# A change to a kernel

A Trainium2 kernel in raw Bass. Each change is traced through the code before it is run; then its result is given, and at the end why.

## The inputs

From the reference program:

~~~python
D_MODEL = 1024
BATCH = 1
SEQ = 512
DEPTH = 1
DILATED_GROUPS = ((128, 1), (512, 4), (2048, 16))
N_ATT_GROUPS = 3
ATT_HEADS_PER_GROUP = 4
ATT_HEAD_DIM = 128
ATT_WIDTH = N_ATT_GROUPS * ATT_HEADS_PER_GROUP * ATT_HEAD_DIM
ATT_OUT_WIDTH = ATT_HEADS_PER_GROUP * ATT_HEAD_DIM
ATT_Q_BLOCK = 128
ROPE_THETA = 500000.0
ROPE_DIMS = ATT_HEAD_DIM // 4
MLSTM_HEADS = 4
MLSTM_WIDTH = D_MODEL
MLSTM_HEAD_DIM = MLSTM_WIDTH // MLSTM_HEADS
MLSTM_CHUNK = 64
CONV_WIDTH = 4
D_FF = ((8 * D_MODEL // 3 + 127) // 128) * 128
RMS_EPS = 1e-6
COL_SIZES = (ATT_WIDTH, ATT_WIDTH, ATT_WIDTH, 2 * MLSTM_WIDTH, MLSTM_WIDTH, MLSTM_WIDTH,
             MLSTM_HEADS, MLSTM_HEADS, D_MODEL, D_MODEL)
IN_WIDTH = 3 * ATT_WIDTH + 4 * MLSTM_WIDTH + 2 * MLSTM_HEADS + 2 * D_MODEL
DEPTH_2 = 2
N_MIXERS = 2
N_HEADS = 16
HEAD_DIM = 64
N_KV_HEADS = 4
GROUP = N_HEADS // N_KV_HEADS
IDX_HEADS = 8
IDX_DIM = 64
TOPK_MAX = 256
Q_BLOCK = 128
ROPE_THETA_2 = 10000.0
CONV_WIDTH_2 = 3
def setup_inputs(seed=0):
    out = dict(first_inputs(seed))
    for name, value in second_inputs(seed + 1).items():
        if name != "x":
            out[name + "_2"] = value
    return out
def setup_inputs(seed=0):
    import zlib
    import numpy as np
    out = dict(_drawn_inputs(seed))
    spreads = {}
    factors = {'conv_b': 8.0,
     'mlstm_i_bias': 64.0,
     'ffn2_post_g': 3.201,
     'norm1_g_2': 6.359,
     'norm2_g_2': 8.0,
     'attn_q_norm_g_2': 8.0,
     'attn_k_norm_g_2': 8.0,
     'idx_k_ln_g_2': 8.0,
     'idx_k_ln_b_2': 8.0}
    for name, (base, spread) in spreads.items():
        noise = np.random.default_rng([zlib.crc32(name.encode()), seed]).standard_normal(out[name].shape)
        drawn = base * np.exp(spread * noise) if base else spread * noise
        out[name] = __import__('jax').numpy.asarray(drawn.astype(out[name].dtype))
    for name, factor in factors.items():
        out[name] = (out[name] * factor).astype(out[name].dtype)
    return out
~~~

## The kernel

This version passes the check below. Parts that the changes do not touch are left out, as marked.

~~~python
from contextlib import ExitStack
import numpy as np
import concourse.bass as bass
from concourse import mybir
F32 = mybir.dt.float32
F32R = mybir.dt.float32r
BF16 = mybir.dt.bfloat16
I32 = mybir.dt.int32
ALU = mybir.AluOpType
ACT = mybir.ActivationFunctionType
AX = mybir.AxisListType
P = 128
T = 512
D = 1024
DK = D // P
# ... lines 16 to 80 left out
    def tick(self, sem, *event, n=1):
        self.count[sem] += n
        if event:
            self.mark(sem, *event)
        return self.sems[sem], n
# ... lines 86 to 88 left out
    def at(self, *event):
        return ("pe", 1) if self.known is None else self.known[event]
# ... lines 91 to 95 left out
    def wait_ge(self, sem, value):
        if self.made.get(sem, 0) < value:
            self.made[sem] = value
            self.engine.wait_ge(self.sems[sem], value)
# ... lines 100 to 115 left out
    def bank(self):
        while True:
            for b in self.order:
                if not self.busy[b]:
                    self.busy[b] = True
                    self.order.remove(b)
                    self.order.append(b)
                    return b
            yield
    def leave(self, b):
        self.busy[b] = False
# ... lines 127 to 162 left out
        for which in range(2):
# ... lines 164 to 171 left out
    for n in range(DK):
        cols(w, 9736 + n * P)
        cols(A["w_mlstm_branch"][0], n * P)
    second(A["w_out"][0], DK, "W")
    swiglu(A["ffn2_w_gate"][0], A["ffn2_w_up"][0], A["ffn2_w_down"][0])
    w = A["attn_w_in_2"][0]
    cols(w, 2048, 72)
    for c0 in (1536, 1664, 1792, 1920, 1280, 1408, 1024, 1152):
        cols(w, c0)
    for c in range(8):
        cols(w, c * P)
    second(A["attn_w_out_2"][0], DK, "D")
    swiglu(A["ffn_w_gate_2"][0], A["ffn_w_up_2"][0], A["ffn_w_down_2"][0])
    w = A["conv_w_in_2"][0]
    for n in range(DK):
        for j in (1, 2, 0):
            cols(w, j * D + n * P)
    second(A["conv_w_out_2"][0], DK, "K")
    swiglu(A["ffn_w_gate_2"][1], A["ffn_w_up_2"][1], A["ffn_w_down_2"][1])
    return out
F1, MIX, BR1, BR2, WOUT, F2, DSA, DOUT, F3, CONV, COUT, F4, CHUNKS = (
    0, 66, 135, 151, 167, 175, 241, 258, 266, 332, 356, 364, 430)
ON_POOL = range(DSA + 5, DOUT + 2)
FLUSH = (list(range(F1 + 8, F1 + 40, 7)) + list(range(MIX + 6, BR1 + 1, 7)) + [BR1 + 9, BR2 + 2, BR2 + 9]
         + list(range(F2 + 3, F2 + 40, 7)))
ANGLES, SINES = F2 + 30, F2 + 42
NORMED = {1: 4.0, 2: 1.0, 3: 4.0}
GATED = {4: (0, 0), 5: (0, 1), 6: (1, 0), 7: (1, 1)}
SHIFTED = {3: (0, 0), 4: (0, 1), 5: (1, 0), 6: (1, 1)}
def raw_part(m, j):
    _, nk, n, _, _ = m["plan"][j]
    return m["RAWD"][:, j % NRAW, :, :] if n == 512 else m["RAW"][:, j % NRAW, 0:nk, 0:n]
def weight_part(m, part, j):
    _, nk, n, slot, _ = m["plan"][j]
    if n != 512:
        return m[part][:, slot, 0:nk, 0:n]
    if slot in range(NSPL):
        return m[part + "r"][:, slot, :, :]
    return m[part + slot[0]][:, slot[1], :, :]
def modulation(layer, c):
    row = {1: 0, 2: 1, 4: 2, 5: 3}.get(c // 2)
    return c % 2, None if row is None else 4 * layer + row
def vec(m, name, k=0):
    c = COL[name] + k
    return m["VT"][:, c:c + 1]
def shift_column(m, r, k):
    layer, j = SHIFTED[r]
    c = 48 * layer + 24 * j + k
    return m["MOD"][:, c:c + 1]
def pair(m, n):
    c = 4 * (n % 12)
    return m["SM"][:, c:c + 1], m["SM"][:, c + 2:c + 3]
BLOCKS = (0, 3, 2, 1)
PAIRS = ([(0, c) for c in range(4)] + [p for c in range(4) for p in ((3, c), (0, c + 4))]
         + [(3, c) for c in range(4, 8)] + [(tb, c) for tb in (2, 1) for c in range(8)])
OB = ((4, 7), (0, 1))
OUT_AT = (16, 20, 28, 36)
EARLY = 4
def rms_column(tb, c):
    return 32 * (c // 4) + 8 * tb + 2 * (c % 4)
def prob_part(m, p, e):
    W = (PAIRS[p][0] + 1) * P
# ... lines 234 to 239 stand in the diff
def total(m, tb, head):
    c = 16 * (tb % 2) + head
    return m["SM"][:, c:c + 1]
def tensor_program(pe, t, m):
    w, at, tick, behind = Waits(pe, t.sems), t.at, t.tick, Behind()
    PS, C, TS, SETS = m["PS"], m["C"], m["TS"], m["SETS"]
    ident, ones = C[:, C_ID:C_ID + P], C[:, C_ONE:C_ONE + P]
    plan, HH, HL = m["plan"], m["HH"], m["HL"]
    at_i = dict(chunk=0, side=0, avt=False, slow=False)
    free = {}
    def clear(b):
        if b in free:
            w.wait_ge(*at(*free[b]))
    def flush_due(i):
        if i in FLUSH:
            behind.work.append(ada_flush(FLUSH.index(i)))
    def ada_flush(a):
        for _ in range(4):
            yield
        b = yield from behind.bank()
        w.wait_ge(*at("ada sum", a))
        clear(b)
        if modulation(0, a % 12)[1] is None:
            for j in range(3):
                pe.matmul(PS[:, b, j:j + 1], m["ASUM"][:, j * P:(j + 1) * P], ones[:, 0:1], start=True, stop=True)
            pe.matmul(PS[:, b, 3:4], m["ASUM"][:, 3 * P:4 * P], ones[:, 0:1], start=True, stop=True).then_inc(
                *tick("pe", "ada read", a))
        else:
            pe.matmul(PS[0:1, b, :], ones[:, 0:1], m["ASUM"][:, :], start=True, stop=True).then_inc(*tick("pe", "ada read", a))
        free[b] = ("ada mod", a)
        behind.leave(b)
    def side_bank():
        at_i["side"] += 1
        return (at_i["side"] - 1) % 2
    def fm(x, b):
        hi, lo, name = x
        i = at_i["chunk"]
        at_i["chunk"] += 1
        nk, wh, wl = plan[i][1], weight_part(m, "WH", i), weight_part(m, "WL", i)
        w.wait_ge(*at("lo", i))
        clear(b)
        for k in range(nk):
            if name:
                w.wait_ge(*at(*name, k))
            pe.matmul(PS[:, b, :], wh[:, k, :], hi[:, k, :], start=k == 0, stop=False)
            pe.matmul(PS[:, b, :], wh[:, k, :], lo[:, k, :], start=False, stop=False)
            if k < nk - 1:
                pe.matmul(PS[:, b, :], wl[:, k, :], hi[:, k, :], start=False, stop=False)
            else:
                pe.matmul(PS[:, b, :], wl[:, k, :], hi[:, k, :], start=False, stop=True).then_inc(*tick("pe", "mm", i))
            if k % 2:
                behind.step()
        free[b] = ("ev", i)
        flush_due(i)
        return i
    def turn(r, tb):
        for h in range(2):
            b = tb + 4 * h
            w.wait_ge(*at("y", r, tb, h))
            clear(b)
            for j in range(3):
                pe.transpose(PS[:, b, j * P:(j + 1) * P], m["Y"][:, tb % 2, h, j * P:(j + 1) * P], ident)
            pe.transpose(PS[:, b, 3 * P:4 * P], m["Y"][:, tb % 2, h, 3 * P:4 * P], ident).then_inc(*tick("pe", "tr", r, tb, h))
            free[b] = ("H", r, tb, h)
    def head(r, banks):
        i0 = at_i["chunk"]
        at_i["chunk"] += len(banks)
        def part(c, t0, nt):
# ... lines 308 to 310 left out
            if t0 == 0:
                clear(b)
            for k in range(DK):
# ... lines 314 to 317 left out
                ins = pe.matmul(PS[0:n, b, cols], wl[:, k, :], HH[:, k, cols], start=False, stop=k == DK - 1)
                if t0 == 0 and r and c == 2 and k == 3:
                    turn(r, 3)
            if t0 + nt == 4:
                ins.then_inc(*tick("pe", "mm", i))
                free[b] = ("ev", i)
# ... lines 324 to 334 left out
    def down(r, x, nk):
# ... lines 336 to 339 left out
        def piece(e, tb, half):
# ... lines 341 to 343 left out
            if e == 0:
                clear(b)
# ... lines 346 to 348 left out
            for j in range(2):
# ... lines 350 to 354 left out
                ins = pe.matmul(PS[:, b, :], hi[:, k, ts], wl[:, j, :], start=False, stop=k == nk - 1)
            return ins
        for half in range(2):
            for e in range(n - 4 * half):
                for tb in range(4):
                    ins = piece(e, tb, half)
                    if e == n - 1:
                        ins.then_inc(*tick("pe", "f", r, 0, tb))
                    elif tb == 3:
                        ins.then_inc(*tick("pe", "mm", i0 + half * n + e))
            if half == 0:
                t.mark("pe", "mm", i0 + n - 1)
        for tb in range(4):
            for e in range(n - 4, n):
                ins = piece(e, tb, 1)
                if e == n - 1:
                    ins.then_inc(*tick("pe", "f", r, 1, tb))
                elif tb == 3:
                    ins.then_inc(*tick("pe", "mm", i0 + n + e))
# ... lines 374 to 378 left out
        for b in range(8):
            free.pop(b, None)
        for tb in range(2):
            for h in range(2):
                free[tb + 4 * h] = ("H", r, tb, h)
    def turn_vectors(g):
        c0, n = SIZES[g]
        w.wait_ge(*at("vs", g))
        clear(7)
        pe.transpose(PS[:, 7, c0:c0 + n], m["VS"][0:n, g, :], C[0:n, C_ID:C_ID + n]).then_inc(*tick("pe", "vt", g))
        free[7] = ("vec", g)
# ... lines 390 to 403 left out
    def later_vectors():
        for g in range(1, 4):
            w.wait_ge(*at("vs", g))
        for g in range(1, 4):
            c0, n = SIZES[g]
            ins = pe.transpose(PS[:, 7, c0:c0 + n], m["VS"][0:n, g, :], C[0:n, C_ID:C_ID + n])
        ins.then_inc(*tick("pe", "vt", 3))
        free[7] = ("vec", 3)
    ffn(0, 0, later_vectors)
    def gates():
        ig, em = TS[0:4, 0, :], TS[0:4, 8, :]
        for _ in range(18):
# ... lines 416 to 418 left out
        clear(b)
# ... lines 420 to 425 left out
        free[b] = ("avt",)
# ... lines 427 to 429 left out
        for _ in range(4):
            yield
        tok.append(i)
    def to_tokens(i, dst, tok):
        b = yield from behind.bank()
        w.wait_ge(*at("ev", i))
        clear(b)
        for tb in range(3):
            pe.transpose(PS[:, b, tb * P:(tb + 1) * P], dst[:, tb * P:(tb + 1) * P], ident)
        pe.transpose(PS[:, b, 3 * P:4 * P], dst[:, 3 * P:4 * P], ident).then_inc(*tick("pe", "tt", i))
        free[b] = ("tok", i)
# ... lines 441 to 452 left out
    def attention(hd, s, tok):
# ... lines 454 to 456 left out
        for tb in range(4):
            W, ts = (tb + 1) * P, slice(tb * P, (tb + 1) * P)
            for g in range(3):
                w.wait_ge(*at("rope", i0 + 3 * g))
                w.wait_ge(*at("rope", i0 + 3 * g + 1))
                clear(2 + g)
                ins = pe.matmul(PS[:, 2 + g, 0:W], SETS[:, s, 2 * g, ts], SETS[:, s, 2 * g + 1, 0:W], start=True, stop=True)
                free[2 + g] = ("sm", hd, tb)
            ins.then_inc(*tick("pe", "s", hd, tb))
# ... lines 466 to 469 left out
            while done < len(blocks):
# ... lines 471 to 473 left out
                clear(b)
                for j, (g, sb) in enumerate(part):
                    ins = pe.transpose(PS[:, b, j * P:(j + 1) * P], TS[:, g, sb * P:(sb + 1) * P], ident)
                ins.then_inc(*tick("pe", "pt", hd, tb, done))
                free[b] = ("pt read", hd, tb, done)
# ... lines 479 to 483 left out
                if done == 0:
                    clear(7)
                for j, (g, sb) in enumerate(part):
                    w.wait_ge(*at("tok", i0 + 3 * g + 2))
                    ins = pe.matmul(PS[:, 7, 0:P], SETS[:, s, 6 + g, sb * P:(sb + 1) * P], pt[:, j * P:(j + 1) * P],
                                    start=done + j == 0, stop=done + j == len(blocks) - 1)
                ins.then_inc(*tick("pe", "pv", hd, tb, done))
                done += len(part)
            free[7] = ("at", hd, tb)
    pts = [0]
    def conv(i, tok):
        for _ in range(3):
# ... lines 496 to 505 left out
    def mlstm(hd, s, tok):
# ... lines 507 to 511 left out
        clear(b)
        pe.matmul(PS[:, b, :], C[0:4, C_SEL + hd * P:C_SEL + (hd + 1) * P], TS[0:4, 7, :], start=True, stop=True).then_inc(
            *tick("pe", "sel", hd))
        free[b] = ("gap", hd, 3)
        behind.leave(b)
        yield
        for sb in range(4):
# ... lines 519 to 521 left out
            clear(z)
# ... lines 523 to 525 left out
            free[z] = ("mw", hd, sb, "read")
# ... lines 527 to 529 left out
        clear(b)
        for tb in range(4):
            for sb in range(tb + 1):
                w.wait_ge(*at("mw", hd, sb))
                ins = pe.matmul(PS[:, b, tb:tb + 1], TS[:, sb, tb * P:(tb + 1) * P], ones[:, 0:1], start=sb == 0, stop=sb == tb)
        ins.then_inc(*tick("pe", "md", hd))
        free[b] = ("dn", hd)
        behind.leave(b)
        for c in range(2):
            nb = (7, 4)[c]
            w.wait_ge(*at("tok", i0 + 4 + c))
            clear(nb)
            for sb in range(4):
                ns = slice(sb * P, T)
                ins = pe.matmul(PS[:, nb, ns], SETS[:, s, 4 + c, sb * P:(sb + 1) * P], TS[:, sb, ns], start=sb == 0, stop=sb == 3)
            ins.then_inc(*tick("pe", "mn", hd, c))
            free[nb] = ("hm", hd, c)
            yield
        for _ in range(2):
# ... lines 549 to 551 left out
        clear(b)
        for tb in range(3):
            pe.matmul(PS[:, b, tb:tb + 1], TS[:, 0, tb * P:(tb + 1) * P], ones[:, 0:1], start=True, stop=True)
        pe.matmul(PS[:, b, 3:4], TS[:, 0, 3 * P:4 * P], ones[:, 0:1], start=True, stop=True).then_inc(*tick("pe", "mc", hd))
        free[b] = ("mc read", hd)
# ... lines 557 to 561 left out
        clear(b)
        pe.matmul(PS[:, b, :], ones, TS[:, 4, :], start=True, stop=True).then_inc(*tick("pe", "mr", hd))
        free[b] = ("mrs", hd)
# ... lines 565 to 581 left out
        fm(h, side_bank())
        fm((m["ATH"], m["ATL"], ("AT",)), side_bank())
    behind.finish()
    for n in range(DK):
        fm(h, side_bank())
        fm((m["MLH"], m["MLL"], ("ML",)), side_bank())
    down(2, (m["MGH"], m["MGL"], ("MG",)), DK)
    ffn(1, 2)
    at_i["side"] = 2
    head(3, [4, 0, 1])
    B64 = C[:, C_B64:C_B64 + P]
    QT, KD, VV, QI, KI = m["QT"], m["KD"], m["VV"], m["QI"], m["KI"]
    xs = [TS[:, 0, :], TS[:, 1, :], m["ADA"][:, 0, :], m["ADA"][:, 1, :]]
    s2s = [TS[:, 2, :], m["S2"][:, :]]
    ring = dict(x=0, s2=0, s=0)
    held = [False] * 4
    known = set()
    def take_x():
        while held[ring["x"] % 4]:
            behind.step()
        j = ring["x"] % 4
        ring["x"] += 1
        held[j] = True
        return j
    def take_s2():
        ring["s2"] += 1
        return (ring["s2"] - 1) % 2
    def take_s():
        ring["s"] += 1
        return 2 + (ring["s"] - 1) % 3
    def rope(j, source, key, n=P):
        b = yield from behind.bank()
        w.wait_ge(*at(*source))
        clear(b)
        pe.matmul(PS[0:n, b, :], C[0:n, C_R2:C_R2 + n], xs[j][0:n, :], start=True, stop=True).then_inc(*tick("pe", "rot", *key))
        free[b] = ("turned", *key)
        yield
        behind.leave(b)
        yield
        held[j] = False
        known.add(key)
    def index_key(j):
        x, B = xs[j], B64[0:64, 0:64]
        b = yield from behind.bank()
        w.wait_ge(*at("ev", DSA))
        clear(b)
        pe.matmul(PS[0:64, b, :], B, x[0:64, :], start=True, stop=True).then_inc(*tick("pe", "ki mean"))
        free[b] = ("ki centred",)
        yield
        behind.leave(b)
        b = yield from behind.bank()
        clear(b)
        for tb in range(3):
            pe.transpose(PS[:, b, tb * 8:tb * 8 + 8], x[64:72, tb * P:(tb + 1) * P], C[64:72, C_ID + 64:C_ID + 72])
        pe.transpose(PS[:, b, 24:32], x[64:72, 3 * P:4 * P], C[64:72, C_ID + 64:C_ID + 72]).then_inc(*tick("pe", "wi t"))
        free[b] = ("wi",)
        behind.leave(b)
        known.add("wi")
        yield
        s2 = s2s[take_s2()]
        for _ in range(2):
            yield
# ... lines 644 to 654 stand in the diff
        while not {("qi", 0), ("qi", 1), ("qi", 2), ("qi", 3), "wi", "ki2"} <= known:
            yield
        for tb in BLOCKS[1:]:
            W, ts = (tb + 1) * P, slice(tb * P, (tb + 1) * P)
            for hh in range(9):
                if hh < 8:
                    b, r = take_s(), slice(64 * (hh % 2), 64 * (hh % 2) + 64)
                    w.wait_ge(*at("roped", "qi", hh // 2))
                    w.wait_ge(*at("ki twice"))
                    clear(b)
                    pe.matmul(PS[:, b, 0:W], QI[r, hh // 2, ts], KI[r, 0:W], start=True, stop=True).then_inc(
                        *tick("pe", "is", tb, hh))
                    free[b] = ("rel", tb, hh)
                if hh > 0:
                    yield
    def q_tile(c, j):
        s2 = s2s[take_s2()]
        yield
        w.wait_ge(*at("s2", "q", c))
        if c % 4 == 0:
            clear(7)
        for tb in range(4):
            o = rms_column(tb, c)
            ins = pe.matmul(PS[:, 7, o:o + 2], s2[:, tb * P:(tb + 1) * P], B64[:, 0:P:64], start=True, stop=True)
        ins.then_inc(*tick("pe", "rq", c))
        free[7] = ("rq read", c // 4)
        yield from rope(j, ("copied", "q", c), ("q", c))
    def k_tile(c, j):
        s2 = s2s[take_s2()]
        yield
# ... lines 685 to 696 stand in the diff
        b = yield from behind.bank()
        w.wait_ge(*at("copied", "v", c))
        clear(b)
        x = xs[j]
        for tb in range(3):
            pe.transpose(PS[:, b, tb * P:(tb + 1) * P], x[:, tb * P:(tb + 1) * P], ident)
        pe.transpose(PS[:, b, 3 * P:4 * P], x[:, 3 * P:4 * P], ident).then_inc(*tick("pe", "v t", c))
        free[b] = ("vv", c)
        behind.leave(b)
        held[j] = False
    pairs = PAIRS
    ON, MK, IB = m["F16"], m["MK"], m["IDB"]
    def scores(p):
        tb, c = pairs[p]
        W = (tb + 1) * P
        w.wait_ge(*at("roped", "q", c))
        w.wait_ge(*at("kd", c // 2))
        for e in range(2):
            r = slice(64 * e, 64 * e + 64)
            clear(2 + e)
            pe.matmul(PS[:, 2 + e, 0:W], QT[r, c, tb * P:(tb + 1) * P], KD[r, c // 2, 0:W], start=True, stop=False)
        w.wait_ge(*at("mask", tb))
        w.wait_ge(*at("ident"))
        for e in range(2):
            pe.matmul(PS[:, 2 + e, 0:W], IB[:, :], MK[:, tb, 0:W], start=False, stop=True).then_inc(*tick("pe", "qk", p, e))
            free[2 + e] = ("scored", p, e)
    def turned(p):
        tb, c = pairs[p]
        for e in range(2):
            pr = prob_part(m, p, e)[0]
            w.wait_ge(*at("exp", p, e))
            clear(5 + e)
            for sb in range(tb + 1):
                ins = pe.transpose(PS[:, 5 + e, sb * P:(sb + 1) * P], pr[:, sb * P:(sb + 1) * P], ident)
            ins.then_inc(*tick("pe", "turned p", p, e))
            free[5 + e] = ("prob read", p, e)
    def values(p):
        tb, c = pairs[p]
        b = OB[tb % 2][c // 4]
        if c % 4 == 0:
            clear(b)
        for e in range(2):
            o, g, pt = 64 * (2 * (c % 4) + e), c // 2, prob_part(m, p, e)[1]
            w.wait_ge(*at("prob read", p, e))
            w.wait_ge(*at("vv", g // 2))
            for sb in range(tb + 1):
                ins = pe.matmul(PS[:, b, o:o + 64], pt[:, sb * P:(sb + 1) * P],
                                m["VV"][:, sb, g * 64:(g + 1) * 64], start=sb == 0, stop=sb == tb)
            ins.then_inc(*tick("pe", "values", p, e))
    def out_turned(tb):
        for h in range(2):
            b = OB[tb % 2][h]
            w.wait_ge(*at("on", tb, h))
            for j in range(3):
                pe.transpose(PS[:, b, j * P:(j + 1) * P], ON[:, 4 + 2 * (tb % 2) + h, j * P:(j + 1) * P], ident)
            pe.transpose(PS[:, b, 3 * P:4 * P], ON[:, 4 + 2 * (tb % 2) + h, 3 * P:4 * P], ident).then_inc(
                *tick("pe", "out turned", tb, h))
            free[b] = ("o", tb, h)
    def early():
        while ("q", 3) not in known:
            yield
        yield
        for n in range(EARLY + 2):
            if n > 1:
                values(n - 2)
            if 0 < n <= EARLY:
                b = yield from behind.bank()
                clear(b)
                for e in range(2):
                    w.wait_ge(*at("exp", n - 1, e))
                    ins = pe.transpose(PS[:, b, e * P:(e + 1) * P], prob_part(m, n - 1, e)[0], ident)
                ins.then_inc(*tick("pe", "turned p", n - 1))
                for e in range(2):
                    t.mark("pe", "turned p", n - 1, e)
                free[b] = ("prob read", n - 1, 1)
# ... lines 772 to 818 left out
def scalar_program(a, t, m):
    w, at, tick, here, behind = Waits(a, t.sems), t.at, t.tick, t.here, Behind()
    PS, C, TS, SETS, NB, Y = m["PS"], m["C"], m["TS"], m["SETS"], m["NB"], m["Y"]
    X, HH, F16, SM = m["X"], m["HH"], m["F16"], m["SM"]
    eps, plan = C[:, C_EPS:C_EPS + 1], m["plan"]
    at_i = dict(chunk=0, side=0, split=0, avt=False, slow=False)
    def act(out, of, func, *event, **k):
        return a.activation(out, of, func, **k).then_inc(*tick("act", *event))
# ... lines 827 to 830 left out
        for _ in range(4):
# ... lines 832 to 856 left out
        for _ in range(plan[i][1] // 2):
# ... lines 858 to 868 left out
    def square_x(r, tb):
# ... lines 870 to 874 left out
        act(col(20 + tb), col(16 + tb), ACT.Sqrt, "xstd", r, tb, bias=eps, scale=1.0 / D)
    def square_f(r, tb):
# ... lines 877 to 880 left out
        w.wait_ge(*at("fs bias", r))
        w.wait_ge(*here("act"))
        act(col(12 + tb), col(8 + tb), ACT.Sqrt, "fstd", r, tb, bias=col(4 + tb), scale=NORMED[r] / D)
    def high_turned(r, tb):
        ts = slice(tb * P, (tb + 1) * P)
        for h in range(2):
# ... lines 887 to 891 left out
            for j in range(4):
                k, event = 4 * h + j, ("H", r, tb, h, "hi") if j == 3 else ()
                if r:
                    act(HH[:, k, ts], ps[:, j, :], ACT.Identity, *event, bias=shift_column(m, r, k))
                else:
                    act(HH[:, k, ts], ps[:, j, :], ACT.Copy, *event, scale=vec(m, "ffn1_pre_g", k))
    def down(r, nk):
# ... lines 899 to 906 left out
        a.activation(col(24), eps, ACT.Sqrt).then_inc(*tick("act"))
# ... lines 908 to 919 left out
        for tb in range(2):
# ... lines 921 to 949 left out
    a.activation(col(24), eps, ACT.Sqrt).then_inc(*tick("act"))
# ... lines 951 to 964 left out
    def gates():
# ... lines 966 to 971 left out
        act(nz, nz, ACT.Exp, scale=-1.0)
        w.wait_ge(*here("act"))
        act(nz, nz, ACT.Ln, "nz", bias=C[0:4, C_ONE:C_ONE + 1])
        for _ in range(10):
            yield
        w.wait_ge(*at("em in"))
        act(em, em, ACT.Exp, "em", scale=-1.0)
        for _ in range(6):
# ... lines 980 to 993 left out
        for _ in range(3):
# ... lines 995 to 1023 left out
    def attention(hd, s, tok):
        while len(tok) < 9:
            yield
        for tb in range(4):
# ... lines 1028 to 1033 left out
            act(pr, pr, ACT.Exp, "ex", hd, tb, bias=mx, accum_out=l)
# ... lines 1035 to 1055 left out
        for _ in range(3):
# ... lines 1057 to 1082 left out
    def mlstm(hd, s, tok):
        while len(tok) < 8 or not at_i["avt"]:
            yield
        ms, ml = SM[:, 72:76], [TS[:, 5, :], TS[:, 6, :]]
        b = yield from behind.bank()
        behind.leave(b)
        for sb in range(4):
            w.wait_ge(*at("gap", hd, sb))
            act(TS[:, sb, sb * P:T], TS[:, sb, sb * P:T], ACT.Exp, "gate", hd, sb, scale=-1.0)
# ... lines 1092 to 1102 left out
        for _ in range(2):
# ... lines 1104 to 1107 left out
        act(ms, ms, ACT.Sqrt, "ms std", hd, bias=eps, scale=1.0 / 256.0)
# ... lines 1109 to 1138 left out
            w.wait_ge(*at("ev", BR1 + 2 * (n - 3) + 1))
        act(first[n % 3], PS[:, b, :], ACT.Sigmoid, "ev", i)
        fm(), side_bank()
    behind.finish()
    for n in range(DK):
        i, b = fm(), side_bank()
        w.wait_ge(*at("mm", i))
        w.wait_ge(*at("ML", 7))
        if n > 3:
            w.wait_ge(*at("MG", n - 4))
        act(TS[:, n % 4, :], PS[:, b, :], ACT.Sigmoid, "ev", i)
        fm(), side_bank()
        w.wait_ge(*at("mg", n))
        act(m["MGH"][:, n, :], TS[:, n % 4, :], ACT.Copy, "MG", "hi", n)
    down(2, DK)
    ffn(1, 2)
    at_i["side"] = 2
    head()
    xs = [TS[:, 0, :], TS[:, 1, :], m["ADA"][:, 0, :], m["ADA"][:, 1, :]]
    s2s = [TS[:, 2, :], m["S2"][:, :]]
    ring = dict(x=0, s2=0, s=0)
    held, held_by, s2_by = [False] * 4, [None] * 4, [None] * 2
    known = set()
    def take_x(key):
        while held[ring["x"] % 4]:
            behind.step()
        j = ring["x"] % 4
        ring["x"] += 1
        held[j] = True
        if held_by[j]:
            w.wait_ge(*at(*held_by[j]))
        held_by[j] = key
        return j
    def take_s2(key):
        j = ring["s2"] % 2
        ring["s2"] += 1
        if s2_by[j]:
            w.wait_ge(*at(*s2_by[j]))
        s2_by[j] = key
        return s2s[j]
    def take_s():
        ring["s"] += 1
        return 2 + (ring["s"] - 1) % 3
    def rope(j, key):
        b = yield from behind.bank()
        yield
        behind.leave(b)
        yield
        held[j] = False
        known.add(key)
    def index_key(j):
        b = yield from behind.bank()
        yield
        behind.leave(b)
        b = yield from behind.bank()
        behind.leave(b)
        known.add("wi")
        yield
        s2 = take_s2(("ki n",))[0:64, :]
        w.wait_ge(*at("ki centred"))
        act(s2, xs[j][0:64, :], ACT.Square, "ki sq")
        for _ in range(2):
# ... lines 1201 to 1210 stand in the diff
        while not {("qi", 0), ("qi", 1), ("qi", 2), ("qi", 3), "wi", "ki2"} <= known:
            yield
        rel, last = 0, None
        for tb in BLOCKS[1:]:
            W = (tb + 1) * P
            for hh in range(9):
                if hh < 8:
                    b = take_s()
                    w.wait_ge(*at("is", tb, hh))
                    if rel > 1:
                        w.wait_ge(*at("idx", tb if hh > 1 else last, (hh - 2) % 8))
                    act(TS[:, 5 + rel % 2, 0:W], PS[:, b, 0:W], ACT.Relu, "rel", tb, hh)
                    rel += 1
                if hh > 0:
                    yield
            last = tb
    def q_tile(c, j, i, b):
        s2 = take_s2(("rq", c))
        w.wait_ge(*at("copied", "q", c))
        act(s2, PS[:, b, :], ACT.Square, "s2", "q", c)
        t.mark("act", "ev", i)
        yield
        yield from rope(j, ("q", c))
    def k_tile(c, j, i, b):
        s2 = take_s2(("k n", c))
        w.wait_ge(*at("copied", "k", c))
        act(s2, PS[:, b, :], ACT.Square, "s2", "k", c)
        t.mark("act", "ev", i)
        yield
# ... lines 1240 to 1249 stand in the diff
            yield
        for e in range(2):
            src = m["KT"][64 * e:64 * e + 64, c, :]
            w.wait_ge(*at("roped", "k", c))
            act(m["KD"][0:64, 2 * c + e, :], src, ACT.Copy)
            act(m["KD"][64:128, 2 * c + e, :], src, ACT.Copy, "kd", 2 * c + e)
    def v_tile(c, j):
        b = yield from behind.bank()
        w.wait_ge(*at("v t", c))
        act(m["VV"][:, :, c * P:(c + 1) * P], PS[:, b, :].rearrange("p (t n) -> p t n", t=4), ACT.Copy, "vv", c)
        behind.leave(b)
        held[j] = False
    def copied(i, b, key, turned, n=P, scale=1.0):
        j = take_x(turned)
        w.wait_ge(*at("mm", i))
        act(xs[j][0:n], PS[0:n, b, :], ACT.Copy, "copied", *key, scale=scale)
        return j
    pairs = PAIRS
    def roots(half):
        w.wait_ge(*at("rq", 4 * half + 3))
        cols = slice(32 * half, 32 * half + 32)
        act(m["RQ"][:, cols], PS[:, 7, cols], ACT.Sqrt, "rq read", half, bias=eps, scale=1.0 / 64.0)
    def probs(p):
        tb, c = pairs[p]
        for e in range(2):
            pr = prob_part(m, p, e)[0]
            w.wait_ge(*at("scored", p, e))
            act(pr, pr, ACT.Exp, "exp", p, e, bias=least(m, p, e), scale=-1.0, accum_out=total(m, tb, 2 * c + e))
    def turned(p):
        W = (pairs[p][0] + 1) * P
        for e in range(2):
            w.wait_ge(*at("turned p", p, e))
            if p > 1:
                w.wait_ge(*at("values", p - 2, e))
            act(prob_part(m, p, e)[1], PS[:, 5 + e, 0:W], ACT.Copy, "prob read", p, e)
    def out_turned(tb):
        for h in range(2):
            w.wait_ge(*at("out turned", tb, h))
            act(m["OH"][:, 4 * h:4 * h + 4, tb * P:(tb + 1) * P],
                PS[:, OB[tb % 2][h], :].rearrange("p (k t) -> p k t", t=P), ACT.Copy, "o hi", tb, h)
    def early():
        yield
        roots(0)
        while ("q", 3) not in known:
            yield
        yield
        for n in range(EARLY + 2):
            if 0 < n <= EARLY:
                b = yield from behind.bank()
                w.wait_ge(*at("turned p", n - 1))
                act(m["PTE"][:, 2 * n - 2:2 * n, :], PS[:, b, 0:2 * P].rearrange("p (e t) -> p e t", e=2), ACT.Copy,
                    "prob read", n - 1, 1)
                t.mark("act", "prob read", n - 1, 0)
            yield
            if 0 < n <= EARLY:
                behind.leave(b)
            if n < EARLY:
                probs(n)
            yield
        known.add("early")
    w.wait_ge(*at("ada sum", 23))
    w.wait_ge(*at("ada read", 23))
    j = copied(DSA, 4, ("ki",), ("roped", "ki"), 72)
# ... lines 1313 to 1315 left out
    act(m["IDB"][:, :], C[:, C_ID:C_ID + P], ACT.Copy, "ident")
# ... lines 1317 to 1365 left out
def vector_program(v, t, m):
    w, at, tick, here, behind = Waits(v, t.sems), t.at, t.tick, t.here, Behind()
    PS, C, TS, SETS, NB, Y, GP, GN = (m[n] for n in ("PS", "C", "TS", "SETS", "NB", "Y", "GP", "GN"))
    X, HH, HL, F16, SM, VT, MOD, AVT = (m[n] for n in ("X", "HH", "HL", "F16", "SM", "VT", "MOD", "AVT"))
    ident, plan = C[:, C_ID:C_ID + P], m["plan"]
    at_i = dict(chunk=0, side=0, split=0, avt=False, slow=False)
    def tt(out, x, y, op, *event):
        return v.tensor_tensor(out, x, y, op).then_inc(*tick("dve", *event))
    def ts(out, x, s1, s2, op0, op1, *event):
        return v.tensor_scalar(out, x, s1, s2, op0, op1).then_inc(*tick("dve", *event))
# ... lines 1376 to 1381 left out
    def recip(out, x, *event):
        return v.reciprocal(out, x).then_inc(*tick("dve", *event))
    def done():
        w.wait_ge(*here("dve"))
# ... lines 1386 to 1389 left out
        for _ in range(4):
# ... lines 1391 to 1414 left out
        for _ in range(plan[i][1] // 2):
# ... lines 1416 to 1446 left out
    def first_half(r):
        tiles(r)
        w.wait_ge(*at("gp", r))
        if r in NORMED:
            w.wait_ge(*at("fs", r, 0, 3))
            ts(NB[:, 4:8], NB[:, 0:4], NORMED[r] / D, NORMED[r] * EPS, ALU.mult, ALU.add, "fs bias", r)
        done()
        for tb in range(4):
# ... lines 1455 to 1460 left out
    def add(r, tb):
        if r in NORMED:
# ... lines 1463 to 1465 left out
            recip(col(12 + tb), col(12 + tb))
# ... lines 1467 to 1474 left out
    def norm(r, tb):
        w.wait_ge(*at("xstd", r, tb))
        recip(col(20 + tb), col(20 + tb))
# ... lines 1478 to 1519 left out
        for tb in range(2):
# ... lines 1521 to 1610 left out
        for _ in range(4):
# ... lines 1612 to 1616 left out
        for _ in range(4):
# ... lines 1618 to 1627 left out
        for _ in range(9):
# ... lines 1629 to 1638 left out
        for _ in range(3):
# ... lines 1640 to 1664 left out
    def attention(hd, s, tok):
        while len(tok) < 9:
            yield
        for tb in range(4):
# ... lines 1669 to 1685 left out
            recip(l, l)
# ... lines 1687 to 1710 left out
        for _ in range(3):
# ... lines 1712 to 1714 left out
        for which in range(2):
# ... lines 1716 to 1721 left out
    def mlstm(hd, s, tok):
# ... lines 1723 to 1725 left out
        dn, ms = SM[:, 64:68], SM[:, 72:76]
# ... lines 1727 to 1751 left out
        recip(dn, dn)
# ... lines 1753 to 1757 left out
        for _ in range(2):
# ... lines 1759 to 1766 left out
        w.wait_ge(*at("ms std", hd))
        recip(ms, ms)
# ... lines 1769 to 1771 left out
        for tb in range(3):
            ts1(TS[:, 4, tb * P:(tb + 1) * P], ident, ms[:, tb:tb + 1], ALU.mult)
        ts1(TS[:, 4, 3 * P:4 * P], ident, ms[:, 3:4], ALU.mult, "mdg", hd)
# ... lines 1775 to 1803 left out
        i, _ = side_fm()
# ... lines 1805 to 1809 left out
    for n in range(DK):
        ap = TS[:, n % 4, :]
        i, _ = side_fm()
        i2, b = side_fm()
        w.wait_ge(*at("ev", i))
        w.wait_ge(*at("mm", i2))
        tt(ap, ap, PS[:, b, :], ALU.mult, "ev", i2)
        done()
        tt(ap, ap, T1[:, n, :], ALU.add, "mg", n)
        low_part(m["MGL"][:, n, :], ap, m["MGH"][:, n, :], ("MG", "hi", n), "MG", n)
    down(2, DK)
    ffn(1, 2)
    sinT = m["SIN"]
    at_i["side"] = 2
    head()
    QT, QI, KI, KT = m["QT"], m["QI"], m["KI"], m["KT"]
    MASK, WI, M8 = m["MK"], m["WI"], m["M8"]
    xs = [TS[:, 0, :], TS[:, 1, :], m["ADA"][:, 0, :], m["ADA"][:, 1, :]]
    s2s = [TS[:, 2, :], m["S2"][:, :]]
    ring = dict(x=0, s2=0, r=0, s=0)
    held = [False] * 4
    known = set()
    def take_x():
        while held[ring["x"] % 4]:
            behind.step()
        j = ring["x"] % 4
        ring["x"] += 1
        held[j] = True
        return j
    def take_s2():
        ring["s2"] += 1
        return s2s[(ring["s2"] - 1) % 2]
    def take_s():
        ring["s"] += 1
        return 2 + (ring["s"] - 1) % 3
    def rope(j, dst, key, n=P):
        b = yield from behind.bank()
        yield
        ap = TS[0:n, 3 + ring["r"] % 2, :]
        ring["r"] += 1
        w.wait_ge(*at("rot", *key))
        w.wait_ge(*at("cs2"))
        done()
        tt(ap, PS[0:n, b, :], sinT[0:n], ALU.mult, "turned", *key)
        behind.leave(b)
        yield
        w.wait_ge(*at("by cos", *key))
        done()
        tt(dst, dst, ap, ALU.add, "roped", *key)
        held[j] = False
        known.add(key)
    def index_key(j):
        xw = xs[j]
        x = xw[0:64, :]
        b = yield from behind.bank()
        yield
        w.wait_ge(*at("ki mean"))
        stt(x, PS[0:64, b, :], -1.0 / 64.0, x, ALU.mult, ALU.add, "ki centred")
        behind.leave(b)
        b = yield from behind.bank()
        w.wait_ge(*at("wi t"))
        ts1(WI[:, :], PS[:, b, 0:32], float(8 ** -0.5 * 64 ** -0.5), ALU.mult, "wi")
# ... lines 1872 to 1890 stand in the diff
        known.add("ki2")
    tri = C[:, C_TRI:C_TRI + P]
    GT, EQ = TS[:, 8, :], TS[:, 7, :]
    def score_room(tb):
        return m["SC%d" % tb][:, 0:(tb + 1) * P]
    def indexer():
        while not {("qi", 0), ("qi", 1), ("qi", 2), ("qi", 3), "wi", "ki2"} <= known:
            yield
        ts1(MASK[:, 0, 0:P], tri, MASKED, ALU.max, "mask", 0)
        rel = 0
        for tb in BLOCKS[1:]:
            W, sc = (tb + 1) * P, score_room(tb)
            for hh in range(9):
                if hh < 8:
                    take_s()
                if hh > 0:
                    ap, wi = TS[:, 5 + rel % 2, 0:W], WI[:, tb * 8 + hh - 1:tb * 8 + hh]
                    rel += 1
                    w.wait_ge(*at("rel", tb, hh - 1))
                    done()
                    if hh == 1:
                        ts1(sc, ap, wi, ALU.mult, "idx", tb, 0)
                    else:
                        stt(sc, ap, wi, sc, ALU.mult, ALU.add, "idx", tb, hh - 1)
                    yield
            done()
            tt(sc[:, W - P:W], sc[:, W - P:W], tri, ALU.add)
            known.add(("idx", tb))
    def choose():
        for tb in BLOCKS[1:]:
            W, sc = (tb + 1) * P, score_room(tb)
            wk, src = m["SCW"][:, 0:W], sc
            for n in range(16):
                done()
                v.max(M8[:, :], src).then_inc(*tick("dve"))
                if n < 15:
                    done()
                    v.match_replace(wk, M8[:, :], src, -3.4e38).then_inc(*tick("dve"))
                    src = wk
                yield
            cnt, need = SM[:, 44 + 4 * tb:45 + 4 * tb], SM[:, 46 + 4 * tb:47 + 4 * tb]
            thr, gt, eq = M8[:, 7:8], GT[:, 0:W], EQ[:, 0:W]
            done()
            v.tensor_scalar(gt, sc, thr, None, ALU.is_gt, ALU.add, accum_out=cnt).then_inc(*tick("dve"))
            done()
            ts(need, cnt, -1.0, 128.0, ALU.mult, ALU.add)
            ts1(eq, sc, thr, ALU.is_equal)
            done()
            v.tensor_tensor_scan(wk, eq, eq, 0.0, ALU.add, ALU.bypass).then_inc(*tick("dve"))
            done()
            stt(eq, wk, need, eq, ALU.is_le, ALU.mult)
            done()
            tt(gt, gt, eq, ALU.add)
            done()
            ts(MASK[:, tb, 0:W], gt, -1.0, -MASKED, ALU.add, ALU.mult, "mask", tb)
            known.add(("mask", tb))
            yield
    def rounds():
        while ("idx", BLOCKS[1]) not in known:
            yield
        while ("idx", BLOCKS[2]) not in known:
            next(choice)
            yield
            yield
        while True:
            for n in range(4):
                if n < 3 or ("mask", BLOCKS[1]) in known:
                    next(choice)
                yield
    choice = choose()
    def q_tile(c, j):
        take_s2()
# ... lines 1963 to 1979 stand in the diff
        b = yield from behind.bank()
        behind.leave(b)
        held[j] = False
    pairs = PAIRS
    def roots(half):
        cols = m["RQ"][:, 32 * half:32 * half + 32]
        w.wait_ge(*at("rq read", half))
        recip(cols, cols)
        done()
        ts1(cols, cols, -0.125, ALU.mult, "rq done", half)
    def probs(p):
        tb, c = pairs[p]
        W = (tb + 1) * P
        w.wait_ge(*at("rq done", c // 4))
        for e in range(2):
            col_ = rms_column(tb, c) + e
            w.wait_ge(*at("qk", p, e))
            if p > 3:
                w.wait_ge(*at("turned p", p - 4, e))
            v.tensor_scalar(prob_part(m, p, e)[0], PS[:, 2 + e, 0:W], m["RQ"][:, col_:col_ + 1], None, ALU.mult, ALU.min,
                            accum_out=least(m, p, e)).then_inc(*tick("dve", "scored", p, e))
    def by_tokens(tb):
        l = SM[:, 16 * (tb % 2):16 * (tb % 2) + 16]
        place = BLOCKS.index(tb)
        w.wait_ge(*at("values", PAIRS.index((tb, 7)), 1))
        if place > 1:
            w.wait_ge(*at("out turned", BLOCKS[place - 2], 1))
        recip(l, l)
        done()
        for h in range(2):
            tt(F16[:, 4 + 2 * (tb % 2) + h, :].rearrange("p (a d) -> p a d", d=64),
               PS[:, OB[tb % 2][h], :].rearrange("p (a d) -> p a d", d=64),
               l[:, 8 * h:8 * h + 8].unsqueeze(2).to_broadcast([P, 8, 64]), ALU.mult, "on", tb, h)
    def out_low(tb):
        for h in range(2):
            low_part(m["OL"][:, 4 * h:4 * h + 4, tb * P:(tb + 1) * P],
                     PS[:, OB[tb % 2][h], :].rearrange("p (k t) -> p k t", t=P),
                     m["OH"][:, 4 * h:4 * h + 4, tb * P:(tb + 1) * P], ("o hi", tb, h), "o", tb, h)
    def early():
        yield
        roots(0)
        while ("q", 3) not in known:
            yield
        yield
        for n in range(EARLY + 2):
            if 0 < n <= EARLY:
                b = yield from behind.bank()
            if n < EARLY:
                probs(n)
            yield
            if 0 < n <= EARLY:
                behind.leave(b)
            yield
        known.add("early")
    j = take_x()
    first_qi = take_x()
    behind.work.append(index_key(j))
    for c in range(4):
        if c > 1:
            side_fm()
        j = take_x() if c else first_qi
        behind.work.append(rope(j, QI[:, c, :], ("qi", c)))
# ... lines 2042 to 2069 left out
        for _ in range(2):
# ... lines 2071 to 2097 left out
def pool_program(g, t, m):
    w, at, tick, here, behind = Waits(g, t.sems), t.at, t.tick, t.here, Behind()
    TS, A, VS, ADA, ASUM, CA = m["TS"], m["A"], m["VS"], m["ADA"], m["ASUM"], m["CA"]
    at_i = dict(loaded=0)
    def tt(out, x, y, op, *event):
        return g.tensor_tensor(out, x, y, op).then_inc(*tick("pool", *event))
# ... lines 2104 to 2158 left out
    g.dma_start(m["POSI"][:, :], A["positions_2"][0:1, :].to_broadcast([P, T])).then_inc(*tick("pos", "pos", n=16))
# ... lines 2160 to 2162 left out
    xs = [TS[:, 0, :], TS[:, 1, :], ADA[:, 0, :], ADA[:, 1, :]]
# ... lines 2164 to 2178 left out
        for _ in range(plan[i][1] // 2):
# ... lines 2180 to 2187 left out
    def rope(j, dst, source, key, n=P):
        w.wait_ge(*at(*source))
        w.wait_ge(*at("cs2"))
        tt(dst, xs[j][0:n], cosT[0:n], ALU.mult, "by cos", *key)
# ... lines 2192 to 2197 left out
    def index_key(j):
# ... lines 2199 to 2204 left out
        for _ in range(2):
# ... lines 2206 to 2208 left out
        for _ in range(3):
            yield
        yield from rope(j, m["KI"][0:64, :], ("ki n",), ("ki",), 64)
# ... lines 2212 to 2214 left out
    def k_tile(c, j):
# ... lines 2216 to 2220 left out
        for _ in range(5):
            yield
        yield from rope(j, m["KT"][:, c, :], ("k n", c), ("k", c))
# ... lines 2224 to 2262 left out
def sync_program(sp, t, m):
    w, at, tick = Waits(sp, t.sems), t.at, t.tick
    A, VS, RAW, plan = m["A"], m["VS"], m["RAW"], m["plan"]
    def load(j):
        pieces, nk, n, _, _ = plan[j]
# ... lines 2268 to 2274 left out
    def all_tokens(name, r, out, row):
        sp.dma_start(out.rearrange("p h n -> p (h n)"), row.to_broadcast([P, D])).then_inc(*tick(name, name, r, n=16))
# ... lines 2277 to 2342 left out
    for tb in range(4):
        store("x half", tb, 0)
    for tb in range(3):
# ... lines 2346 to 2348 left out
def build(nc, A, out, cst, cs_tab, fm_tab):
    with ExitStack() as ctx:
        base = 16512
        top = [base]
        def at(name, shape, dt, off):
            return nc.alloc_sbuf_tensor_at(name, shape, dt, offset=off)
# ... lines 2355 to 2396 left out
        over("KT", [P, 2, T], F32, 51584)
# ... lines 2398 to 2428 left out
        mem["SM"] = new("SM", [P, 80])
# ... lines 2430 to 2433 left out
        mem["PS"] = ctx.enter_context(nc.psum_tensor("PS", [P, 8, 512], F32))
# ... lines 2435 to 2485 left out
~~~

## The check

Each version is built for the chip and then run in the instruction-level simulator with its race detector on. The run must end, and the outputs must be finite and agree with the reference within bounds. A version can fail by a data race, a semaphore race, a deadlock, NaN or inf, wrong values, a read of memory that it has not written, or a refusal by the build. The simulator fills memory that was never written with NaN and refuses most reads of bytes that still belong to an earlier tile. The race detector takes semaphore waits and drains, with what follows from them, as order. Queue order serves between TensorE's matmuls and transposes, except in the row-tile case below; on another engine it does not order a compute instruction's write after an earlier compute instruction's read, whatever the distance. It also counts as data races, when nothing orders them, two engines on one PSUM bank and 32-partition quadrant, reads included; two matmuls from different row tiles of one tiling mode into one bank and quadrant; and two Pool instructions in which different Q7 cores both read or both write the same 16 partitions, the cores being counted from each operand's start partition. A wait on an engine's compute instruction covers its earlier compute instructions. Most reads of SBUF or PSUM bytes last written under another tensor's name are refused, padding included.

## Change 1, to the kernel above

~~~diff
--- before.py
+++ after.py
@@ -234,6 +234,8 @@
     if p < EARLY:
         return m["PRE"][:, 2 * p + e, :], m["PTE"][:, 2 * p + e, :]
     return m["F17"][:, (2 * p + e) % 8, 0:W], m["F16"][:, (2 * p + e) % 4, 0:W]
+def key_rms(m, c):
+    return m["SM"][:, 60 + 8 * c:60 + 8 * c + (8, 8, 4)[c]]
 def least(m, p, e):
     c = 32 + (2 * p + e) % 12
     return m["SM"][:, c:c + 1]
@@ -644,11 +646,24 @@
         b = yield from behind.bank()
         w.wait_ge(*at("ki sq"))
         clear(b)
-        pe.matmul(PS[0:64, b, :], B, s2[0:64, :], start=True, stop=True).then_inc(*tick("pe", "ki var"))
+        for tb in range(4):
+            ins = pe.matmul(PS[:, b, tb:tb + 1], s2[0:64, tb * P:(tb + 1) * P], B64[0:64, 0:1], start=True, stop=True)
+        ins.then_inc(*tick("pe", "ki var"))
         free[b] = ("ki std",)
         behind.leave(b)
-        for _ in range(3):
-            yield
+        yield
+        yield
+        b = yield from behind.bank()
+        w.wait_ge(*at("ki root"))
+        clear(b)
+        rms = key_rms(m, 2)
+        for tb in range(4):
+            ins = pe.matmul(PS[0:64, b, tb * P:(tb + 1) * P], rms[:, tb:tb + 1].to_broadcast([P, 64]), ident, start=True, stop=True)
+        ins.then_inc(*tick("pe", "ki rms"))
+        free[b] = ("ki scaled",)
+        yield
+        behind.leave(b)
+        yield
         yield from rope(j, ("ki n",), ("ki",), 64)
         known.add("ki2")
     def indexer():
@@ -685,12 +700,26 @@
         b = yield from behind.bank()
         w.wait_ge(*at("s2", "k", c))
         clear(b)
-        pe.matmul(PS[:, b, :], B64, s2, start=True, stop=True).then_inc(*tick("pe", "kv", c))
+        for tb in range(4):
+            ins = pe.matmul(PS[:, b, 2 * tb:2 * tb + 2], s2[:, tb * P:(tb + 1) * P], B64[:, 0:P:64], start=True, stop=True)
+        ins.then_inc(*tick("pe", "kv", c))
         free[b] = ("k std", c)
         yield
         behind.leave(b)
         yield
-        for _ in range(5):
+        yield
+        b = yield from behind.bank()
+        w.wait_ge(*at("k root", c))
+        clear(b)
+        rms = key_rms(m, c)
+        for tb in range(4):
+            ins = pe.matmul(PS[:, b, tb * P:(tb + 1) * P], rms[:, 2 * tb:2 * tb + 2].unsqueeze(2).to_broadcast([P, 2, 64]), ident,
+                            start=True, stop=True)
+        ins.then_inc(*tick("pe", "k rms", c))
+        free[b] = ("k n", c)
+        yield
+        behind.leave(b)
+        for _ in range(3):
             yield
         yield from rope(j, ("k n", c), ("k", c))
     def v_tile(c, j):
@@ -1201,10 +1230,14 @@
             yield
         b = yield from behind.bank()
         w.wait_ge(*at("ki var"))
-        act(s2, PS[0:64, b, :], ACT.Sqrt, "ki std", bias=eps[0:64], scale=1.0 / 64.0)
-        behind.leave(b)
-        for _ in range(3):
-            yield
+        act(key_rms(m, 2), PS[:, b, 0:4], ACT.Sqrt, "ki std", bias=eps, scale=1.0 / 64.0)
+        behind.leave(b)
+        yield
+        yield
+        b = yield from behind.bank()
+        yield
+        behind.leave(b)
+        yield
         yield from rope(j, ("ki",))
         known.add("ki2")
     def indexer():
@@ -1240,10 +1273,14 @@
         b = yield from behind.bank()
         yield
         w.wait_ge(*at("kv", c))
-        act(s2, PS[:, b, :], ACT.Sqrt, "k std", c, bias=eps, scale=1.0 / 64.0)
-        behind.leave(b)
-        yield
-        for _ in range(5):
+        act(key_rms(m, c), PS[:, b, 0:8], ACT.Sqrt, "k std", c, bias=eps, scale=1.0 / 64.0)
+        behind.leave(b)
+        yield
+        yield
+        b = yield from behind.bank()
+        yield
+        behind.leave(b)
+        for _ in range(3):
             yield
         yield from rope(j, ("k", c))
         for _ in range(4):
@@ -1872,19 +1909,23 @@
         behind.leave(b)
         known.add("wi")
         yield
-        s2 = take_s2()[0:64, :]
+        take_s2()
         for _ in range(2):
             yield
         b = yield from behind.bank()
         behind.leave(b)
         w.wait_ge(*at("ki std"))
-        recip(s2, s2)
-        done()
-        tt(x, x, s2, ALU.mult)
+        recip(key_rms(m, 2), key_rms(m, 2), "ki root")
+        yield
+        yield
+        b = yield from behind.bank()
+        yield
+        w.wait_ge(*at("ki rms"))
+        tt(x, x, PS[0:64, b, :], ALU.mult, "ki scaled")
+        behind.leave(b)
         done()
         ts(x, x, vec(m, "idx_k_ln_g_2")[0:64], vec(m, "idx_k_ln_b_2")[0:64], ALU.mult, ALU.add, "ki n")
-        for _ in range(3):
-            yield
+        yield
         yield from rope(j, KI[0:64, :], ("ki",), 64)
         done()
         copy(KI[64:128, :], KI[0:64, :], "ki twice")
@@ -1963,17 +2004,23 @@
         yield
         yield from rope(j, QT[:, c, :], ("q", c))
     def k_tile(c, j):
-        s2, x, kt = take_s2(), xs[j], KT[:, c, :]
+        take_s2()
+        x, kt = xs[j], KT[:, c, :]
         yield
         b = yield from behind.bank()
         yield
         behind.leave(b)
         yield
         w.wait_ge(*at("k std", c))
-        recip(s2, s2)
-        done()
-        tt(x, x, s2, ALU.mult, "k n", c)
-        for _ in range(5):
+        recip(key_rms(m, c), key_rms(m, c), "k root", c)
+        yield
+        yield
+        b = yield from behind.bank()
+        yield
+        w.wait_ge(*at("k rms", c))
+        tt(x, x, PS[:, b, :], ALU.mult, "k n", c)
+        behind.leave(b)
+        for _ in range(3):
             yield
         yield from rope(j, kt, ("k", c))
     def v_tile(c, j):
~~~

### Trace

**Step 1. Hunks.**
- 1: adds `key_rms`, a view of SM columns 60:68 (c=0), 68:76 (c=1), 76:80 (c=2).
- 2: tensor `index_key`. The variance becomes four N=1 matmuls, then a second bank holds a broadcast matmul, "ki rms". New waits and counts.
- 3: tensor `k_tile`. Four N=2 matmuls, then "k rms" in a second bank.
- 4, 5: scalar. Sqrt of 4 or 8 columns into SM, with a second `bank()` to mirror the rotation.
- 6: vector `index_key`. Reciprocal in SM ("ki root"), multiply from PSUM ("ki scaled"), then "ki n".
- 7: vector `k_tile`. The same with "k root" and "k n".

**Step 2. SM columns.** SM is `[P, 80]`, so 76+4 = 80 is in bounds. `total` uses 0..31 and `least` uses 32..43. In `choose`, `cnt` and `need` at tb=3 are 56 and 58, and at tb=1 they are 48 and 50. mLSTM used 64:68 and 72:76 in an earlier phase, long ordered. No printed user collides. Each column is written by the Sqrt before the reciprocal reads it.

**Step 3. Arithmetic.** For k, `s2[:, tb]` is stationary [128,128] and `B64[:, 0:P:64]` moving [128,2]. The output is tokens by two heads, columns 2tb and 2tb+1, 8 in all. This matches `PS[:, b, 0:8]`.
The second matmul gives out[m,n] = sum over k of rms[k, m//64]·I[k,n] = rms[n, m//64], the inverse deviation of token n in head m//64, laid out like x.
For ki, K=64, M=128, N=1 gives columns 0..3. The broadcast `[P,64]` gives 64 rows, and the read is `PS[0:64, b, :]`. Scale 1/64 and eps are unchanged.
Each matmul is a complete group, so a later `start=True` clearing the bits harms nothing, as the Trainium skill's PSUM page says that only bits and no data are cleared.

**Step 4. Operand legality.** A zero-step later dim on a stationary SBUF operand fits start plus step/count pairs, with partitions from dim 0. Outputs have ≤512 columns in one bank. Sqrt reads PSUM and writes SBUF fp32. The vector multiply has only one PSUM input. Nothing is refused on these facts.

**Step 5. Semaphore chain.** "kv" → Sqrt "k std" → reciprocal "k root" → matmul "k rms" → "k n". Each link waits on the previous event. The multiply reads x after "k rms", which follows "k std" and the copy. For ki, x was written by "ki centred", an earlier DVE instruction than "ki root", which the tensor wait covers. `done()` separates "ki scaled" from the affine.
Slot `s2` is reused after "k n" or "ki n", each later than the matmul that read it. `free[b]` becomes "k n" or "ki scaled", the last reader of the second bank.

**Step 6. Do the mirrored generators yield equally in `index_key`?** After the variance bank is left, tensor has yield, yield, bank, yield, leave, yield, rope. Scalar has the same. Vector leaves, runs the reciprocal, then yield, yield, bank, yield, leave, yield, rope. These agree.

**Step 7. And in `k_tile`?** Tensor: leave, yield, yield, bank. Scalar: leave, yield, yield, bank. Vector: leave, yield, reciprocal, yield, yield, bank, which is three yields against two. From that leave to rope, vector has 7 and the others 6. Does the vector take another bank?
Count steps from k0's append, with k1 at +4, q0 at +8 and q1 at +12 (four steps per chunk with nk=8).
- Tensor requests: k0@2, k0@5, k1@6, k0@9, k1@9, q0@10, k1@13, q1@14.
- Vector requests: k0@2, k0@6, k1@6, k0@10, k1@10, q0@10, k1@14, q1@14.

The sequence k0,k0,k1,k0,k1,q0,k1,q1 is the same if work runs in append order. `bank()` takes the first idle bank and moves it to the back.

**Step 8. Busy banks.** With two banks A and B, tensor gets k0 A, k0 B, k1 A, k0 B, k1 A, q0 B, k1 A, q1 B. Vector at 6 gives k0 B and k1 A. At 10 k0 gets B and k1 A, and q0 finds none; at 11 k0 leaves B and q0 takes B. At 14 k1 gets A and q1 B. The banks are identical, and q2 at 18 is in step again. With more banks the rotation also follows request order. The step skew therefore changes no bank. The order list and `step` are left out, so this rests on append order.

**Step 9. Can the skew deadlock?** Tensor at 10 clears B for q0 and waits for "turned k 0", which vector issues at 11. Vector's `indexer` part at 11 runs before it. Inside a block it consumes `rel(tb, hh-1)`, whose matmul tensor issued one step earlier; at a block start it needs the same step, which would close a cycle.
From the end of `head`: index work completes "ki2" at step 11 and the rope of qi3, appended after it, completes at 14, so blocks start near 14, 22 and 30. k0 is appended at 23, so the critical step is 33, in mid-block. Tensor has passed step 32's index matmul before q0. No cycle. For q1 at 36, the needed "turned q 0" is vector step 34. That also closes.

**Step 10. Other waits under the delay.** Vector runs "k n" at 7, after tensor's "k rms" at 5, which needs "k root" at 4. Tensor's rope waits for it at 9, and scalar's q0 reuse of s2 at about 9. Scalar's KD copies come four yields after rope, later than vector's roped at 12. Pool's k rope keeps `range(5)`, measured from the old "k std" place, about two steps beyond "k n".
Pool's ki rope keeps `range(3)`, which now lands on the step of "ki n" itself. Vector's earlier "by cos" waits concern qi ropes that Pool issues about two steps ahead. Part of the Pool code is left out; the printed lines show no cycle.

**Step 11. Weighing.** The riskiest new access is vector's `PS[:, b, :]` in `k_tile`, whose bank is requested a step late. `self.order.remove(b)` with `self.order.append(b)` and the unchanged request sequence keep it on tensor's bank. What remains is the unseen stepper and any unseen SM user. The forecast is a pass, with real doubt on the uneven yields.

Verdict before the run: it passes the check (chance of passing: 70 in 100).

### Result

The version was refused by the build.

~~~text
AssertionError: matmul: the stationary operand (lhsT) lowers to [[80, 128], [1, 2], [0, 64]], which must be a [K, M] pattern with exactly one free dimension (got 3 dims including the partition dim); slice or rearrange lhsT so its free dims merge (the compiler back end: "RHS AP can only have one free dimension")
  line 822, in tensor_program: fm(h, side_bank())
  line 293, in fm: behind.step()
  line 111, in step: if next(g, self) is self:
  line 716, in k_tile: ins = pe.matmul(PS[:, b, tb * P:(tb + 1) * P], rms[:, 2 * tb:2 * tb + 2].unsqueeze(2).to_broadcast([P, 2, 64]), ident,
~~~

## Trying a fix

The message refuses a stationary operand that lowers to `[[80, 128], [1, 2], [0, 64]]`. The 80 is the row of `SM`, 128 its partitions, `[1, 2]` the two adjacent head columns of `rms[:, 2 * tb:2 * tb + 2]`, and `[0, 64]` the zero-step dim from `unsqueeze(2).to_broadcast([P, 2, 64])`. Steps 1 and 0 cannot merge, so two free dims remain where one is allowed. Step 4 of the trace judged only the general operand form. The change's `k rms` matmul in `k_tile` brought this in. The repair has to give each head its own stationary column, broadcast 64 times, and its own 64 output partitions. Two matmuls per `tb` do that without a new buffer, bank or semaphore event. The `ki rms` operand is already `[P, 64]` with one free dim; the two-column `B64[:, 0:P:64]` is a moving operand. Neither needs mending.

~~~diff
--- before.py
+++ after.py
@@ -714,6 +714,7 @@
         rms = key_rms(m, c)
         for tb in range(4):
-            ins = pe.matmul(PS[:, b, tb * P:(tb + 1) * P], rms[:, 2 * tb:2 * tb + 2].unsqueeze(2).to_broadcast([P, 2, 64]), ident,
-                            start=True, stop=True)
+            for e in range(2):
+                ins = pe.matmul(PS[64 * e:64 * e + 64, b, tb * P:(tb + 1) * P],
+                                rms[:, 2 * tb + e:2 * tb + e + 1].to_broadcast([P, 64]), ident, start=True, stop=True)
         ins.then_inc(*tick("pe", "k rms", c))
         free[b] = ("k n", c)
~~~

Each stationary operand now has one free dim, `[0, 64]`, and head `e` lands on partitions `64 * e` to `64 * e + 63`, as in `x`. Eight complete groups fill the bank, and the last one carries `k rms`. All use the same 128 contraction rows, so no two row tiles meet. New risk lies in the output start at partition 64. The extra vector yield in `k_tile` and unseen users of `SM` were never run and may hide a second fault. A pass is more likely than not. Chance of passing: 73 in 100.

The patched version passed the check.

The run confirms that the split operand builds and that the outputs agree with the reference; the patched version was not run on a chip. The patch cures the fault for the check. It keeps the change's plan and takes one more matmul per `tb`, issuing eight in place of four for "k rms". The output start at partition 64 and the extra vector yield, both named as risks, passed in the same run. No other printed place needs mending.

## Why change 1 failed

The rule that decides the case comes from the message: a matmul's stationary operand is a [K, M] pattern with exactly one free dimension. Before the change, `k_tile` passed `B64` itself as the stationary operand, a plain block of columns, and the head structure lay in its contents. The change moved that structure into the access pattern, where two heads need a dim of their own.

On a chip. The build refuses this version, so no program exists and nothing reaches a chip.

The trace in hindsight. Step 4 went wrong. It said "A zero-step later dim on a stationary SBUF operand fits start plus step/count pairs, with partitions from dim 0" and closed with "Nothing is refused on these facts". That is the general form of an engine operand. That a matmul's stationary side takes two free dims was assumed from it, and the step never wrote out the pattern. Other stationary operands printed, such as `s2[:, tb * P:(tb + 1) * P]` or `ones`, have one free dim, so this operand was the new shape to doubt.

Step 11 then named the vector's `PS[:, b, :]` in `k_tile` as the riskiest access and put real doubt on the uneven yields. The patched version keeps both and passes, so they were no fault for this check.

To carry over. When a change gives a matmul a new view as its stationary operand, broadcast or not, write out the step/count pairs and check that the free dims merge into one; a column broadcast does, a pair of columns each repeated 64 times does not.
